# Transformer layer: two feed-forward blocks around latent attention and gated linear attention

A Trainium2 kernel in Tile, and a series of changes to it. Each change is traced through the code, then its result is given.

The kernel runs one layer on two token blocks of 128 rows, with D = 2048. The first feed-forward block opens with 48 loads from `w_open`, taken in three groups of 1, 5 and 10 contraction rows, whose products collect in the PSUM accumulators `pacc` and then in `sums` tiles. SP loads weights, ACT and DVE split them into F32R high and low parts, and PE runs three matmuls per product and token block; of the three groups only the first multiplies fp32 operands directly. Modulation units from `ada_q` are interleaved by `fill`, and `h_tiles` turns each finished pair of columns into the next rows of the left operand. Tiles rotate through tagged slots, tracked reads and writes order the engines, and `issue_after` and `keep_in_program_order` add ordering edges.

## The inputs

The reference program's inputs, by name, type and shape:

~~~text
x: float32 [1, 256, 2048]
c: float32 [1, 2048]
positions: int32 [1, 256]
w_ada: float32 [1, 2048, 18432]
b_ada: float32 [1, 18432]
g_ffn1: float32 [1, 2048]
w1_a: float32 [1, 2048, 5632]
w3_a: float32 [1, 2048, 5632]
w2_a: float32 [1, 5632, 2048]
g_mix: float32 [1, 2048]
w_in: float32 [1, 2048, 8272]
g_q_lat: float32 [1, 512]
w_uq: float32 [1, 512, 1536]
g_qn: float32 [1, 128]
g_qr: float32 [1, 64]
g_kv_lat: float32 [1, 512]
w_ukv: float32 [1, 512, 2048]
g_kn: float32 [1, 128]
g_kr: float32 [1, 64]
w_gk_up: float32 [1, 16, 512]
b_gk: float32 [1, 512]
g_gla: float32 [1, 256]
w_proj_a: float32 [1, 1024, 2048]
w_proj_b: float32 [1, 1024, 2048]
w_out: float32 [1, 2048, 2048]
g_ffn2: float32 [1, 2048]
w1_b: float32 [1, 2048, 5632]
w3_b: float32 [1, 2048, 5632]
w2_b: float32 [1, 5632, 2048]
g_final: float32 [1, 2048]
~~~

## The kernel

This version passes the check below. Parts that the changes do not touch are left out, as marked.

~~~python
import math
from contextlib import ExitStack, nullcontext
import numpy as np
import concourse.bass as bass
import concourse.tile as tile
from concourse import mybir
from concourse._compat import with_exitstack
F32 = mybir.dt.float32
F32R = mybir.dt.float32r
I32 = mybir.dt.int32
AF = mybir.ActivationFunctionType
ALU = mybir.AluOpType
AX = mybir.AxisListType
PSUM = bass.MemoryType.PSUM
P = 128
D = 2048
S = 256
TB = 2
KT = D // P
DFF = 5632
NC_FF = DFF // 512
H = 8
EPS = 1e-6
NEG = -3.0e38
MAGIC = 1.5 * 2.0 ** 23
# ... lines 26 to 28 left out
R_GQR, R_GKR, R_GGLA, R_FREQ = 0, 64, 128, 384
NPRO = 6
GROUPS = (1, 5, 10)
STARTS = [sum(GROUPS[:g]) for g in range(len(GROUPS))]
EVERY = [(c, wi) for c in range(NPRO) for wi in range(2)]
FRONT = [[], EVERY[-4:], EVERY[:4]]
def opening_order():
    slots = []
    for gi, (k0, nk) in enumerate(zip(STARTS, GROUPS)):
        by_row = nk - 2 if gi == len(GROUPS) - 1 else nk
        last = FRONT[gi + 1] if gi + 1 < len(GROUPS) else []
        slots += [(gi, *e, k0 + k) for k in range(by_row) for e in FRONT[gi]]
        slots += [(gi, *e, k0 + k) for e in FRONT[gi] for k in range(by_row, nk)]
        slots += [(gi, *e, k0 + k) for e in EVERY if e not in FRONT[gi] + last for k in range(nk)]
        slots += [(gi, *e, k0 + k) for e in last for k in range(nk)]
    return [slots[q:q + 4] for q in range(0, len(slots), 4)]
@with_exitstack
def layer_kernel(ctx: ExitStack, tc: tile.TileContext, a: dict):
    nc = tc.nc
    PE, ACT, DVE, POOL, SP = nc.tensor, nc.scalar, nc.vector, nc.gpsimd, nc.sync
    const = ctx.enter_context(tc.tile_pool(name="const", bufs=1))
    wk = ctx.enter_context(tc.tile_pool(name="wk", bufs=2, reuse_waits="tile"))
    raws = ctx.enter_context(tc.tile_pool(name="raws", bufs=3, reuse_waits="tile"))
    hl = ctx.enter_context(tc.tile_pool(name="hl", bufs=6, reuse_waits="tile"))
    hTp = ctx.enter_context(tc.tile_pool(name="hTp", bufs=1, reuse_waits="tile"))
    psA = ctx.enter_context(tc.tile_pool(name="psA", bufs=2, space=PSUM, reuse_waits="tile"))
    psB = ctx.enter_context(tc.tile_pool(name="psB", bufs=4, space=PSUM, reuse_waits="tile"))
    def bank(name):
        return psB.tile([P, 512], F32, tag="bank", name=name)
    def acc_tile(name):
        return psA.tile([P, TB, 512], F32, tag="acc", name=name)
    def wkA(name):
        return wk.tile([P, 1024], F32, tag="wA", name=name)
    def wkB(name):
        return wk.tile([P, 1024], F32, tag="wB", name=name)
    x_sb = const.tile([P, TB, D], F32, name="x_sb")
    small = const.tile([P, 604], F32, name="small")
    cT, ident, cols, tri, strict, ind = (small[:, 0:16], small[:, 16:144], small[:, 144:346], small[:, 346:474],
                                         small[:, 474:602], small[:, 602:604])
    mhalf = const.tile([P, 16], F32, name="mhalf")
    POOL.memset(mhalf, -0.5)
    mod = const.tile([P, 144], F32, name="mod")
    rows = const.tile([P, 160], F32, name="rows")
    posi = const.tile([P, TB], I32, name="posi")
    ab = [const.tile([P, 2 * KT], F32, name=f"ab{i}") for i in range(3)]
    def rstd_of(dst, ss, n, width):
        t = wk.tile([P, 16], F32, tag="st", name="var", bufs=4)
        DVE.tensor_scalar(t[:, :width], ss, scalar1=1.0 / n, scalar2=EPS, op0=ALU.mult, op1=ALU.add)
        POOL.tensor_tensor(dst, t[:, :width], mhalf[:, :width], op=ALU.pow)
    def load_unit(ap, width=2048, pool=None):
        raw = pool() if pool else raws.tile([P, 2048], F32, tag="raw", name="raw")
        SP.dma_start(raw[:, :width], ap)
        return raw
    last_cast = [None]
    def split_raw(raw, src_cols, n):
        res = []
        per = max(1, (src_cols // n) // 2)
        k = 0
        while k * n < src_cols:
            w = min(per * n, src_cols - k * n)
            wh = hl.tile([P, 1024], F32R, tag="wh", name="wh")
            wl = hl.tile([P, 1024], F32R, tag="wl", name="wl")
            src = raw[:, k * n:k * n + w]
            last_cast[0] = ACT.copy(wh[:, :w], src)
            DVE.tensor_tensor(wl[:, :w], src, wh[:, :w].bitcast(F32), op=ALU.subtract)
            for q in range(w // n):
                res.append((wh[:, q * n:(q + 1) * n], wl[:, q * n:(q + 1) * n]))
            k += w // n
        return res
    def unit_parts(ap, nkt, n):
        return split_raw(load_unit(ap, nkt * n), nkt * n, n)
    def mm3(out, xh, xl, wh, wl, start, stop):
        PE.matmul(out, xh, wh, start=start, stop=False)
        PE.matmul(out, xh, wl, start=False, stop=False)
        PE.matmul(out, xl, wh, start=False, stop=stop)
    rate = [0.0, 0.0]
    def gemm(acc, units, n=512, tbm=None, mid=None, hook=None):
# ... lines 106 to 109 left out
        def run(tb, parts, i, xs, k0):
            for j, (wh, wl) in enumerate(parts):
                xh, xl = xs(k0 + j, tb)
                out = acc[tb][:, :n] if isinstance(acc, list) else acc[:, tb, :n]
                mm3(out, xh, xl, wh, wl, start=(i + j == 0), stop=(i + j == total - 1))
        for ui, (ap, nkt, k0, xs) in enumerate(units):
# ... lines 116 to 118 left out
            if tbm[0] <= ui < tbm[1]:
                held.append((parts, i, xs, k0))
                run(0, *held[-1])
                if ui == tbm[1] - 1:
                    if mid:
                        mid()
                    for h in held:
                        run(1, *h)
            else:
                for j, part in enumerate(parts):
                    if hook and j > 0 and ui + j / nkt in hook:
                        hook[ui + j / nkt]()
                    for tb in range(TB):
                        run(tb, [part], i + j, xs, k0 + j)
            i += nkt
            rate[1] += rate[0]
            while rate[1] >= 1.0:
                fill(1)
                rate[1] -= 1.0
        if hook and len(units) in hook:
            hook[len(units)]()
    ada_q = []
    last_ada = [None]
    ada_done = set()
    def ada_unit(c_bc, j, kt, pool=None):
        ada_done.add((j, kt))
        raw = load_unit(a["w_ada"][j, kt], pool=pool)
        dst = mod[:, j * 16 + kt:j * 16 + kt + 1]
        last_ada[0] = DVE.scalar_tensor_tensor(out=raw, in0=raw, scalar=1.0, in1=c_bc, op0=ALU.mult,
                                               op1=ALU.mult, accum_out=dst)
    def fill(k):
        while k > 0 and ada_q:
            ada_q.pop(0)()
            k -= 1
    def need(j, kt):
        while (j, kt) not in ada_done:
            fill(1)
    def q_ada(c_bc, j):
        for kt in range(KT):
            ada_q.append(lambda kt=kt: ada_unit(c_bc, j, kt))
    warm = []
    pacc = []
    def keep_warm(n):
        for _ in range(n):
            tc.keep_in_program_order(PE.matmul(warm[0], warm[1], warm[1], start=True, stop=True))
    def load_c(pool, first=False):
        c_bc = pool.tile([P, D], F32, tag="cbc", name="c_bc")
        if not first:
            ACT.dma_start(c_bc, a["c"].to_broadcast([P, D]))
            ACT.activation(c_bc, c_bc, AF.Silu)
            return c_bc
        SP.dma_start(small[:, 0:144], a["small"][:, 0:144])
        ones = hl.tile([P, 1024], F32, tag="wh", name="ones")[:, :P]
        POOL.memset(ones, 1.0)
        warm.extend([pacc[0][:, 0, 0:P], ones])
        ACT.activation(mod[:, 0:16], mhalf, AF.Silu)
        sT = wk.tile([P, 16], F32, tag="st", name="silu_c", bufs=4)
        ACT.activation(sT, cT, AF.Silu)
        keep_warm(6)
        for kg in range(4):
            ps = bank("c_ps")
            for k in range(4):
                tc.keep_in_program_order(
                    PE.transpose(ps[:, k * P:(k + 1) * P], sT[:, kg * 4 + k:kg * 4 + k + 1].broadcast_to([P, P]), ident))
            ACT.copy(c_bc[:, kg * 512:(kg + 1) * 512], ps)
        keep_warm(12)
        return c_bc
    def mod_cols(i, lo, hi, c_g):
        sh, sc = 3 * i * 16, (3 * i + 1) * 16
        need(3 * i, hi - 1)
        need(3 * i + 1, hi - 1)
        t = wk.tile([P, 16], F32, tag="st", name="modt", bufs=4)
        w = hi - lo
        DVE.tensor_tensor(ab[i][:, KT + lo:KT + hi], mod[:, sh + lo:sh + hi],
                          cols[:, C_BADA + sh + lo:C_BADA + sh + hi], op=ALU.add)
        DVE.tensor_tensor(t[:, :w], mod[:, sc + lo:sc + hi],
                          cols[:, C_BADA + sc + lo:C_BADA + sc + hi], op=ALU.add)
        DVE.scalar_tensor_tensor(out=ab[i][:, lo:hi], in0=t[:, :w], scalar=1.0,
                                 in1=cols[:, c_g + lo:c_g + hi], op0=ALU.add, op1=ALU.mult)
    def gate_rows(pool, i, scale, name):
        j = 3 * i + 2
        g = pool.tile([P, D], F32, tag="ring", name=name)
        have = set()
        def cols_of(kg):
            if kg not in have:
                have.add(kg)
                need(j, kg * 4 + 3)
                col = wk.tile([P, 16], F32, tag="st", name="gcol", bufs=4)
                k0 = j * 16 + kg * 4
                DVE.tensor_tensor(col[:, 0:4], mod[:, k0:k0 + 4],
                                  cols[:, C_BADA + k0:C_BADA + k0 + 4], op=ALU.add)
                if scale != 1.0:
                    DVE.tensor_scalar(col[:, 0:4], col[:, 0:4], scalar1=scale, scalar2=None, op0=ALU.mult)
                ps = bank("gate_ps")
                PE.transpose(ps[:4, :P], col[:, 0:4], ident)
                row = wk.tile([4, P], F32, tag="grow", name="gate_row", bufs=1)
                ACT.copy(row, ps[:4, :P])
                dst = a["scratch"][i, kg * 512:(kg + 1) * 512]
                POOL.dma_start(dst.rearrange("(k n) -> k n", k=4), row)
                POOL.dma_start(g[:, kg * 512:(kg + 1) * 512],
                               dst.rearrange("(o n) -> o n", o=1).to_broadcast([P, 512]))
            return g[:, kg * 512:(kg + 1) * 512]
        return cols_of
    ss_t = const.tile([P, TB, 4], F32, name="ss_t")
    rs_t = const.tile([P, TB], F32, name="rs_t")
    def sumsq_chunk(tb, n, eng=ACT, early=False):
        j = hl.tile([P, 1024], F32, tag="wl", name="junk") if early else wkA("junk")
        xv, acc = x_sb[:, tb, n * 512:(n + 1) * 512], ss_t[:, tb, n:n + 1]
        if eng is ACT:
            ACT.activation(j[:, :512], xv, AF.Square, accum_out=acc)
        else:
            DVE.scalar_tensor_tensor(out=j[:, :512], in0=xv, scalar=1.0, in1=xv, op0=ALU.mult,
                                     op1=ALU.mult, accum_out=acc)
    def early_rstd():
        t = wk.tile([P, 16], F32, tag="st", name="ssum", bufs=4)
        DVE.tensor_reduce(t[:, 0:TB], ss_t, axis=AX.X, op=ALU.add)
        DVE.tensor_scalar(t[:, TB:2 * TB], t[:, 0:TB], scalar1=1.0 / D, scalar2=EPS, op0=ALU.mult, op1=ALU.add)
        return POOL.tensor_tensor(rs_t, t[:, TB:2 * TB], mhalf[:, 0:TB], op=ALU.pow)
    def finish_rstd(tb):
        t = wk.tile([P, 16], F32, tag="st", name="ssum", bufs=4)
        DVE.tensor_reduce(t[:, 0:1], ss_t[:, tb, 0:3], axis=AX.X, op=ALU.add)
        DVE.tensor_scalar(t[:, 1:2], t[:, 0:1], scalar1=1.0 / D, scalar2=EPS, op0=ALU.mult, op1=ALU.add)
        DVE.tensor_scalar(t[:, 2:3], ss_t[:, tb, 3:4], scalar1=1.0 / D, scalar2=t[:, 1:2],
                          op0=ALU.mult, op1=ALU.add)
        POOL.tensor_tensor(rs_t[:, tb:tb + 1], t[:, 2:3], mhalf[:, 0:1], op=ALU.pow)
    def new_hT_tb(tb):
        return (hTp.tile([P, KT, P], F32R, tag=f"hTh{tb}", name="hTh"),
                hTp.tile([P, KT, P], F32R, tag=f"hTl{tb}", name="hTl"))
    def next_hT(i):
        hT = []
        def then(tb):
            hT.append(new_hT_tb(tb))
            for kg in range(4):
                with tc.high_priority() if kg == 0 else nullcontext():
                    norm_T(hT, i, tb, kg * 4, 4)
        return hT, then
    def new_hT():
        return [new_hT_tb(tb) for tb in range(TB)]
    def xs_of(hT):
        return lambda k, tb: (hT[tb][0][:, k, :], hT[tb][1][:, k, :])
    def norm_T(hT, i, tb, k0, nk):
        mod_T(hT, i, tb, k0, nk, xn_T(tb, k0, nk))
    last_xn = [None]
    def xn_T(tb, k0, nk, in_order=False):
        w = nk * P
        xn = wkA("xn")
        last_xn[0] = ACT.mul(xn[:, :w], x_sb[:, tb, k0 * P:k0 * P + w], rs_t[:, tb:tb + 1])
        ps = bank("xT")
        for k in range(nk):
            t = PE.transpose(ps[:, k * P:(k + 1) * P], xn[:, k * P:(k + 1) * P], ident)
            if in_order:
                tc.keep_in_program_order(t)
        return ps
    def mod_T(hT, i, tb, k0, nk, ps, early=False):
        w = nk * P
        hf = wkB("hf")
        for k in range(nk):
            kt = k0 + k
            o, s_ = hf[:, k * P:(k + 1) * P], ps[:, k * P:(k + 1) * P]
            if k % 2 == 0 and not early:
                DVE.tensor_scalar(o, s_, scalar1=ab[i][:, kt:kt + 1],
                                  scalar2=ab[i][:, KT + kt:KT + kt + 1], op0=ALU.mult, op1=ALU.add)
            else:
                ACT.activation(o, s_, AF.Identity, scale=ab[i][:, kt:kt + 1],
                               bias=ab[i][:, KT + kt:KT + kt + 1])
        hi = hT[tb][0][:, k0:k0 + nk, :]
        lo = hT[tb][1][:, k0:k0 + nk, :]
        hv = hf[:, :w].rearrange("p (k t) -> p k t", k=nk)
        ACT.copy(hi, hv)
        DVE.tensor_tensor(lo, hv, hi.bitcast(F32), op=ALU.subtract)
    def ffn_act(acc1, acc3):
        s = wkA("silu")
        sv = s.rearrange("p (t n) -> p t n", t=TB)
        ACT.activation(sv, acc1, AF.Silu)
        g = wkB("gact")
        DVE.tensor_tensor(g.rearrange("p (t n) -> p t n", t=TB), acc3, sv, op=ALU.mult)
        return g
    def ffn_gT(g, ring, name):
        gT = ring.tile([P, 2, 4, S], F32R, tag="ring", name=name)
# ... lines 298 to 307 left out
        return gT
    def resid(acc, g, n, tbs, tail=False, then=None):
        with tc.high_priority() if tail and n == 3 else nullcontext():
            resid_ops(acc, g, n, tbs, tail)
        if tail and n == 3:
            for tb in tbs:
                then(tb)
# ... lines 315 to 326 left out
    def add_product(units, g, n, tail, then, tbm, hook=None):
        g(n)
        if tail and n == 3:
            y = [bank("y0"), bank("y1")]
            gemm(y, units, tbm=tbm, mid=lambda: resid(y, g, n, [0], True, then))
            resid(y, g, n, [1], True, then)
        else:
            y = acc_tile("y")
            gemm(y, units, hook=hook)
            resid(y, g, n, [0, 1], tail)
    def ffn_down(w2, chunks, gTs, flush, g, tail, after=None, then=None):
        def xs_g(i):
            return lambda k, tb: (gTs[i][:, 0, k, tb * P:(tb + 1) * P],
                                  gTs[i][:, 1, k, tb * P:(tb + 1) * P])
        for n in range(4):
            add_product([(w2[c, n], 4, 0, xs_g(i)) for i, c in enumerate(chunks)], g, n, tail, then,
                        (len(chunks) - 3, len(chunks)), hook={2: flush} if n == 0 else None)
            if after:
                after(n)
    def up_units(w, c, xs):
        return [(w[kg, c], 4, kg * 4, xs) for kg in range(4)]
    def ffn_up(w1, w3, chunks, ring, xs, first=False):
        gTs, late = [], []
        def flush():
            while late:
                gTs.append(ffn_gT(late.pop(0), ring, "gT"))
        for c in chunks:
            a1 = acc_tile("a1")
            gemm(a1, up_units(w1, c, xs), tbm=(0, 3) if first and c == chunks[0] else None)
            flush()
            a3 = acc_tile("a3")
            gemm(a3, up_units(w3, c, xs))
            late.append(ffn_act(a1, a3))
        return gTs, flush
    ADA_END = 5
    RATE = 0.75
    with tc.tile_pool(name="f1", bufs=1, reuse_waits="tile") as f1, \
            tc.tile_pool(name="f1r", bufs=7, reuse_waits="tile") as f1r:
        raws_of = opening_order()
        last_group = len(GROUPS) - 1
        late, gTs, todo, g_of, silu_of, sums = [], [], [], {}, {}, {}
        n_raw = [0]
        def ramp_raw(ring=None):
            n_raw[0] += 1
            if ring is None:
                ring = n_raw[0] % 4 == 0 and n_raw[0] > 9 and not late and not gTs
            return (f1r.tile([P, 2048], F32, tag="ring", name="raw") if ring else
                    raws.tile([P, 2048], F32, tag="raw", name="raw"))
        pacc.extend([acc_tile("pacc"), acc_tile("pacc")])
        c_bc = load_c(f1, True)
        for kt in range(KT):
            for j in (1, 0):
                ada_q.append(lambda kt=kt, j=j: ada_unit(c_bc, j, kt, ramp_raw))
        n_ada = len(ada_q)
        for j in (2, 3, 4, 5):
            q_ada(c_bc, j)
        n_all = len(ada_q)
        for tb in range(TB):
            SP.dma_start(x_sb[:, tb, :], a["x"][tb])
        hT = new_hT()
        xs = xs_of(hT)
        early = (2, 3, 5, 6, 7, 9, 10, 12)
        marks = [(len(early) - 1, early[-1]), (25, n_ada), (len(raws_of), n_ada + ADA_END)]
        def target(r):
            if r < len(early):
                return early[r]
            for (r0, n0), (r1, n1) in zip(marks, marks[1:]):
                if r <= r1:
                    return n0 + (n1 - n0) * (r - r0) // (r1 - r0)
        xnT, hfs, lows = {}, {}, []
        first_hf = [None]
        h_rows = [(k, 1) for k in range(6)] + [(k, 2) for k in range(6, KT, 2)]
        def x_block(tb, k0):
            ps = xn_T(tb, k0, 4, True)
            for k in range(4):
                xnT[k0 + k, tb] = ps[:, k * P:(k + 1) * P]
            return ps
        def keep_x(tb, k0, ps):
            ACT.copy(x_sb[:, tb, k0 * P:(k0 + 4) * P], ps)
            for k in range(4):
                xnT.pop((k0 + k, tb))
        def h_tiles(known):
            while h_rows:
                k0, n = h_rows[0]
                if any((j, k) not in (known if n > 1 else ada_done) for j in range(2) for k in range(k0, k0 + n)):
                    return
                h_rows.pop(0)
                mod_cols(0, k0, k0 + n, C_GF1)
                hf = wkB("hf") if k0 else hl.tile([P, 1024], F32, tag="wh", name="hf")
                hf = hf[:, :TB * n * P].rearrange("p (t k n) -> p t k n", t=TB, k=n)
                for k in range(n):
                    scale, bias = ab[0][:, k0 + k:k0 + k + 1], ab[0][:, KT + k0 + k:KT + k0 + k + 1]
                    if (k0 + k, 0) in xnT:
                        for tb in range(TB):
                            with tc.issue_after(last_xn[0].ins):
                                first_hf[0] = ACT.activation(hf[:, tb, k], xnT[k0 + k, tb], AF.Identity, scale=scale, bias=bias)
                    else:
                        with tc.issue_after(last_cast[0].ins) if n > 1 else nullcontext():
                            ACT.activation(hf[:, :, k], x_sb[:, :, (k0 + k) * P:(k0 + k + 1) * P], AF.Identity,
                                           scale=scale, bias=bias)
                hfs[k0] = hf
                if k0 >= GROUPS[0]:
                    high_tiles(k0, n, hf)
        def high_tiles(k0, n, hf):
            for tb in range(TB):
                ACT.copy(hT[tb][0][:, k0:k0 + n, :], hf[:, tb])
            lows.append((k0, n, hf))
        def low_tiles():
            while lows:
                k0, n, hf = lows.pop(0)
                for tb in range(TB):
                    DVE.tensor_tensor(hT[tb][1][:, k0:k0 + n, :], hf[:, tb],
                                      hT[tb][0][:, k0:k0 + n, :].bitcast(F32), op=ALU.subtract)
        def pieces(acc):
            if isinstance(acc, list):
                return [(acc[tb].unsqueeze(1), slice(tb, tb + 1)) for tb in range(TB)]
            return [(acc, slice(0, TB))]
        def add_up(r, gi, e):
            c, wi = e
            acc = pacc[slot_of[e]]
            if c not in sums:
                sums[c] = [f1r.tile([P, 2, TB, 512], F32, tag="ring", name=f"sum{c}"), set()]
            dst, have = sums[c]
            if wi in have:
                for p, ts in pieces(acc):
                    DVE.tensor_tensor(dst[:, wi, ts], p, dst[:, wi, ts], op=ALU.add)
                return
            have.add(wi)
            def copies():
                for p, ts in pieces(acc):
                    ACT.copy(dst[:, wi, ts], p)
            if gi:
                todo.append((r + 1, copies))
            else:
                copies()
        def silu(c):
            silu_of[c] = wkA("silu")
            ACT.activation(silu_of[c], sums[c][0][:, 0].rearrange("p t n -> p (t n)"), AF.Silu)
        def glu(c):
            g_of[c] = wkB("gact")
            DVE.tensor_tensor(g_of[c], sums[c][0][:, 1].rearrange("p t n -> p (t n)"), silu_of.pop(c), op=ALU.mult)
        def finished(r, gi, e):
            if gi < last_group and e in FRONT[gi + 1] and e in FRONT_OPEN:
                return
            add_up(r, gi, e)
            free_slots.append(slot_of.pop(e))
            if gi == last_group:
                c, wi = e
                todo.append((r + 1, lambda: glu(c) if wi else silu(c)))
                if wi:
                    late.append(c)
                    if c < NPRO - 1:
                        todo.append((r + 3, lambda: gTs.append(ffn_gT(g_of.pop(c), f1r, "gT"))))
        def do_todo(upto):
            with tc.issue_after(last_cast[0].ins):
                for t in [t for t in todo if t[0] <= upto]:
                    todo.remove(t)
                    t[1]()
        def product(r, gi, e, k, weights):
            first = e not in slot_of
            if first:
                slot_of[e] = free_slots.pop(0)
            acc = pacc[slot_of[e]]
            last = k == STARTS[gi] + GROUPS[gi] - 1
            stop = last and not (gi < last_group and e in FRONT[gi + 1] and e in FRONT_OPEN)
            for tb in range(TB):
                out = acc[tb] if isinstance(acc, list) else acc[:, tb, :]
                if gi == 0:
                    PE.matmul(out, hfs[k][:, tb, 0], weights, start=first, stop=stop)
                else:
                    mm3(out, *xs(k, tb), *weights, start=first, stop=stop)
            if last:
                finished(r, gi, e)
        FRONT_OPEN = FRONT[1][1:] + FRONT[2]
        for tb in range(TB):
            for n in range(4):
                sumsq_chunk(tb, n, ACT if n == 3 or tb + n == 3 else DVE, True)
        pow_ = early_rstd()
        fill(1)
        tc.add_manual_dep(last_ada[0].ins, pow_.ins.name,
                          mybir.DependencyInfo(mybir.DependencyClass.Sync, mybir.DependencyReason.SCHED_ONLY),
                          reason="GpSimd first: it waits while VectorE reads two operands from SBUF")
        fill(1)
        SP.dma_start(small[:, 144:604], a["small"][:, 144:604])
        first = [(k0, tb, x_block(tb, k0)) for k0 in (0, 4) for tb in range(TB)]
        for k0, tb, ps in first[2:]:
            keep_x(tb, k0, ps)
        keep_warm(6)
        x_blocks = [lambda: keep_x(0, 0, first[0][2]), lambda: keep_x(1, 0, first[1][2])]
        x_blocks += [lambda tb=tb, k0=k0: keep_x(tb, k0, x_block(tb, k0)) for k0 in (8, 12) for tb in range(TB)]
        pacc.append([bank("pacc0"), bank("pacc1")])
        slot_of, free_slots = {}, [0, 1, 2]
        x_again = [lambda tb=tb: SP.dma_start(x_sb[:, tb, :], a["x"][tb]) for tb in range(TB)]
        for r, grp in enumerate(raws_of):
            known = set(ada_done)
            fill(int(target(r)) - (n_all - len(ada_q)))
            if r == 0:
                h_tiles(known)
            raw = ramp_raw(True if grp[0][0] == 0 else None)
            SP.dma_start(raw, a["w_open"][r])
            if grp[0][0] == 0:
                weights = [raw[:, q * 512:(q + 1) * 512] for q in range(4)]
            else:
                if grp[0][0] == 1 and len(pacc) < 4:
                    pacc.append([bank("pacc2"), bank("pacc3")])
                    free_slots.insert(0, 3)
                weights = split_raw(raw, 2048, 512)
                do_todo(r)
            if r == 3:
                high_tiles(0, 1, hfs[0])
            low_tiles()
            h_tiles(known)
            assert not h_rows or all(k < h_rows[0][0] for _, _, _, k in grp), (r, grp, h_rows)
            if any(k0 <= k < k0 + n for k0, n, _ in lows for _, _, _, k in grp):
                low_tiles()
            for q, ((gi, c, wi, k), w) in enumerate(zip(grp, weights)):
                product(r, gi, (c, wi), k, w)
                if gi == 0 and x_blocks and q < 3:
                    with tc.issue_after(first_hf[0].ins):
                        x_blocks.pop(0)()
            if not h_rows and x_again:
                x_again.pop(0)()
            if grp[-1][0] == last_group and (c, wi) not in FRONT[-1] and 3 in free_slots:
                free_slots.remove(3)
        do_todo(len(raws_of) + 3)
        with tc.issue_after(last_cast[0].ins):
            ACT.dma_start(posi, a["pos"])
            ACT.dma_start(rows[:, 0:128], a["rows"][:, 0:128].to_broadcast([P, 128]))
            ACT.dma_start(rows[:, 128:160], a["freq"].to_broadcast([P, 32]))
        rate[0] = RATE
        g_row = gate_rows(f1r, 0, 0.5, "ga1")
        ffn_down(a["w2_a"], list(range(NPRO)), gTs, lambda: gTs.append(ffn_gT(g_of.pop(NPRO - 1), f1r, "gT")), g_row, False)
        chunks = range(NPRO, NC_FF)
        gTs, flush = ffn_up(a["w1_a"], a["w3_a"], chunks, f1r, xs)
        mod_cols(1, 0, 16, C_GMX)
        hT, then = next_hT(1)
        ffn_down(a["w2_a"], list(chunks), gTs, flush, g_row, True, after=lambda n: fill(1000 if n == 2 else 0),
                 then=then)
        rate[0] = 0.0
    xs = xs_of(hT)
    def parts_T(dst_hi, dst_lo, src):
        ACT.copy(dst_hi, src)
        DVE.tensor_tensor(dst_lo, src, dst_hi.bitcast(F32), op=ALU.subtract)
    def v3(t, n=512):
        return t.rearrange("p (t n) -> p t n", t=TB)[:, :, :n]
    win = a["w_in"]
    def in_units(i):
        return [(win[kg, i], 4, kg * 4, xs) for kg in range(4)]
    I_KV, I_GA, I_GO, I_H, I_GB = 0, 1, 5, 7, 11
    with tc.tile_pool(name="mx", bufs=1, reuse_waits="tile") as mx:
        m_sb = mx.tile([P, TB, D], F32, name="m_sb")
        oT = lambda name: (mx.tile([P, 8, S], F32R, tag="oTh", name=name + "h"),
                           mx.tile([P, 8, S], F32R, tag="oTl", name=name + "l"))
        with tc.tile_pool(name="mla", bufs=1, reuse_waits="tile") as ml:
            posf = ml.tile([P, TB], F32, name="posf")
# ... lines 582 to 588 left out
            a1r = ml.tile([P, 64], F32R, name="a1r")
# ... lines 590 to 592 left out
            turn, tx, tr = part(2), part(3), part(4)
            def frac(dst, src):
                DVE.tensor_scalar(tr, src, scalar1=MAGIC, scalar2=None, op0=ALU.add)
                DVE.tensor_scalar(tr, tr, scalar1=-MAGIC, scalar2=None, op0=ALU.add)
                DVE.tensor_tensor(dst, src, tr, op=ALU.subtract)
# ... lines 598 to 610 left out
            sn, cs, nsn = tbv(part(5)), tbv(part(6)), tbv(part(7))
            def sin_of(dst):
                DVE.tensor_scalar(tx, turn, scalar1=2.0 * math.pi, scalar2=3.1415925,
                                  op0=ALU.mult, op1=ALU.min)
                DVE.tensor_scalar(tx, tx, scalar1=-3.1415925, scalar2=None, op0=ALU.max)
                ACT.activation(dst.rearrange("p t f -> p (t f)"), tx, AF.Sin)
# ... lines 617 to 625 left out
            for g in (gq, rows[:, 64:128]):
                ta = ml.tile([P, TB, 64], F32, name=f"ta{len(tabs)}")
                tb_ = ml.tile([P, TB, 64], F32, name=f"tb{len(tabs)}")
# ... lines 629 to 635 left out
            gqk = ml.tile([P, 1], F32, name="gqk")
            DVE.scalar_tensor_tensor(out=gqk, in0=cols[:, C_GQN:C_GQN + 1], scalar=scale,
                                     in1=cols[:, C_GKN:C_GKN + 1], op0=ALU.mult, op1=ALU.mult)
            def latent(parts, c_g, name):
                junk = wkA("junk")
                ss = wk.tile([P, 16], F32, tag="st", name="lss", bufs=4)
                rs = ml.tile([P, TB], F32, tag="lrs", name="lrs", bufs=2)
# ... lines 643 to 653 left out
                hi = ml.tile([P, 4, S], F32R, name=name + "h")
                lo = ml.tile([P, 4, S], F32R, name=name + "l")
# ... lines 656 to 686 left out
            q_done, cq = latent([accs[tb][:, :, 0:256] for tb in range(TB)], C_GQL, "cq")
            def rope(dst, src, tab, nh):
                ta, tbb = tab
                t1 = wkA("rp1")[:, :TB * nh * 64].rearrange("p (t h d) -> p t h d", t=TB, h=nh)
                t2 = wkB("rp2")[:, :TB * nh * 64].rearrange("p (t h d) -> p t h d", t=TB, h=nh)
                bc = lambda t, s: t[:, :, s].unsqueeze(2).broadcast_to([P, TB, nh, s.stop - s.start])
                DVE.tensor_tensor(t1, src, bc(ta, slice(0, 64)), op=ALU.mult)
                DVE.tensor_tensor(t2[:, :, :, 0:32], src[:, :, :, 32:64], bc(tbb, slice(0, 32)), op=ALU.mult)
                DVE.tensor_tensor(t2[:, :, :, 32:64], src[:, :, :, 0:32], bc(tbb, slice(32, 64)), op=ALU.mult)
                DVE.tensor_tensor(dst, t1, t2, op=ALU.add)
            glr = mx.tile([P, TB, 16], F32, name="glr")
            junk = wkA("junk")
            kss = wk.tile([P, 16], F32, tag="st", name="kss", bufs=4)
            krs = ml.tile([P, TB], F32, name="krs")
# ... lines 701 to 711 left out
            kpeT = ml.tile([P, S], F32, name="kpeT")
            qpT = ml.tile([P, 2, S], F32, name="qpT")
            POOL.memset(kpeT[64:P], 0.0)
            POOL.memset(qpT[64:P], 0.0)
            def kpe_done():
                ps = bank("kpe_ps")
                for tb in range(TB):
                    PE.transpose(ps[:64, tb * P:(tb + 1) * P], kpe[:, tb, 0, :], ident)
                ACT.copy(kpeT[0:64], ps[:64, :S])
            def gate_a(n, hook):
                acc = acc_tile("ga")
                gemm(acc, in_units(I_GA + n), hook=hook)
                ACT.activation(m_sb[:, :, n * 512:(n + 1) * 512], acc, AF.Sigmoid)
            oa = oT("oa")
            def mla_pair(hp, k_hook):
# ... lines 727 to 734 left out
                kss = wk.tile([P, 16], F32, tag="st", name="kss", bufs=4)
                DVE.tensor_reduce(kss[:, 0:4], sk[:, :512].rearrange("p (g d) -> p g d", g=4),
                                  axis=AX.X, op=ALU.add)
                krs = ml.tile([P, 4], F32, tag="krs2", name="krs2", bufs=2)
# ... lines 739 to 741 left out
                vv = ml.tile([P, TB, 2, 128], F32, tag="vv", name="vv")
# ... lines 743 to 748 left out
                def queries(hook):
# ... lines 750 to 754 left out
                    qss = wk.tile([P, 16], F32, tag="st", name="qss", bufs=4)
# ... lines 756 to 762 left out
                    qrs = ml.tile([P, 8], F32, tag="qrs", name="qrs", bufs=2)
                    rstd_of(qrs[:, 0:4], qss[:, 0:4], 128, 4)
                    rstd_of(qrs[:, 4:8], qss[:, 4:8], 64, 4)
                    qx = ml.tile([P, 1024], F32, tag="qx", name="qx")
# ... lines 767 to 775 left out
                def tr(name, src, w):
                    ps = bank(name)
                    for h in range(2):
                        for tb in range(TB):
                            PE.transpose(ps[:w, h * S + tb * P:h * S + (tb + 1) * P],
                                         src[:, tb, h, :], ident)
                    return ps
                flat = lambda t: t.rearrange("p h t -> p (h t)")
                def keys_T():
                    st["k"] = ml.tile([P, 2, S], F32, tag="kT", name="kT")
                    ACT.copy(flat(st["k"]), tr("kT_ps", kn, P))
                def queries_T():
                    st["q"] = ml.tile([P, 2, S], F32, tag="qT", name="qT")
                    ACT.mul(flat(st["q"]), tr("qT_ps", st["qn"], P), gqk)
                    ACT.copy(flat(qpT[0:64]), tr("qpT_ps", st["qp0"], 64)[:64, :])
                def scores():
                    st["p"] = []
                    for qb in range(2):
                        L = P * (qb + 1)
# ... lines 795 to 802 left out
                        mxs = wk.tile([P, 16], F32, tag="st", name="mxs", bufs=4)
                        DVE.tensor_reduce(mxs[:, 0:2], sv, axis=AX.X, op=ALU.max)
                        DVE.tensor_scalar(mxs[:, 0:2], mxs[:, 0:2], scalar1=-1.0, scalar2=None, op0=ALU.mult)
                        pr = ml.tile([P, 2, L], F32, tag=f"pr{qb}", name="pr")
# ... lines 807 to 813 left out
                def probs_T():
                    p0, p1 = st["p"]
                    st["pT"] = []
                    for h in range(2):
                        ps = bank("pT_ps")
                        PE.transpose(ps[:, 0:128], p0[:, h, 0:128], ident)
                        PE.transpose(ps[:, 128:256], p1[:, h, 0:128], ident)
                        PE.transpose(ps[:, 256:384], p1[:, h, 128:256], ident)
                        pT = wkA("pT")
                        ACT.copy(pT[:, :384], ps[:, :384])
                        st["pT"].append(pT)
                def outputs():
                    for h in range(2):
                        pT = st["pT"][h]
                        po = bank("o_ps")
                        PE.matmul(po[:, 0:S], vv[:, 0, h, :], pT[:, 0:S], start=True, stop=False)
                        PE.matmul(po[:, P:S], vv[:, 1, h, :], pT[:, S:384], start=False, stop=True)
                        parts_T(oa[0][:, hp * 2 + h, :], oa[1][:, hp * 2 + h, :], po[:, :S])
# ... lines 832 to 840 left out
        def o_xs(o):
            return lambda k, tb: (o[0][:, k, tb * P:(tb + 1) * P], o[1][:, k, tb * P:(tb + 1) * P])
# ... lines 843 to 848 left out
        with tc.tile_pool(name="late", bufs=1, reuse_waits="tile") as lt, ExitStack() as ctx2:
# ... lines 850 to 854 left out
            with tc.tile_pool(name="gla", bufs=1, reuse_waits="tile") as gl:
                ggla = gl.tile([P, 256], F32, name="ggla")
                ACT.dma_start(ggla, a["rows"][:, 128:384].to_broadcast([P, 256]))
                wgk = gl.tile([17, 512], F32, name="wgk")
                ACT.dma_start(wgk, a["w_gk"])
                glrT = gl.tile([17, S], F32, name="glrT")
# ... lines 861 to 865 left out
                la = gl.tile([P, TB, 512], F32, name="la")
# ... lines 867 to 875 left out
                dec = gl.tile([P, 16], F32, name="dec")
# ... lines 877 to 882 left out
                G = {}
                def out_gate(i, hook):
                    go = acc_tile("go")
                    gemm(go, in_units(I_GO + i), hook=hook)
                    G[i] = gl.tile([P, TB, 2, 256], F32, tag="G", name="G")
                    ACT.activation(G[i].rearrange("p t h d -> p t (h d)"), go, AF.Silu)
                    Gv = G[i].rearrange("p t h d -> p (t h) d")
                    DVE.tensor_tensor(Gv, Gv, ggla.unsqueeze(1).broadcast_to([P, 4, 256]), op=ALU.mult)
                def gla_head(h, hook):
# ... lines 892 to 905 left out
                    qd = gl.tile([P, TB, P], F32, tag="qd", name="qd")
                    kd = gl.tile([P, TB, P], F32, tag="kd", name="kd")
                    ke = gl.tile([P, TB, P], F32, tag="ke", name="ke")
                    vg = gl.tile([P, TB, 256], F32, tag="vg", name="vg")
# ... lines 910 to 914 left out
                    at = gl.tile([P, TB, P], F32, tag="at", name="at")
                    POOL.memset(at, 0.0)
                    qkT = gl.tile([P, 512], F32, tag="qkT", name="qkT")
                    st = gl.tile([P, 3, 256], F32, tag="st3", name="st3")
# ... lines 919 to 935 left out
                    def scores():
                        ps = bank("at_ps")
                        for tb in range(TB):
                            PE.matmul(ps[:, tb * P:(tb + 1) * P], qkT[:, S + tb * P:S + (tb + 1) * P],
                                      qkT[:, tb * P:(tb + 1) * P], start=True, stop=True)
                        for tb in range(TB):
                            DVE.copy_predicated(at[:, tb], tri.bitcast(I32), ps[:, tb * P:(tb + 1) * P])
                    out = {}
                    def outputs():
# ... lines 945 to 954 left out
                        gss = wk.tile([P, 16], F32, tag="st", name="gss", bufs=4)
                        grs = gl.tile([P, TB], F32, tag="grs", name="grs", bufs=2)
# ... lines 957 to 968 left out
                    def outputs_T():
                        on = out["on"]
                        ps = bank("ob_ps")
                        for k in range(2):
                            for tb in range(TB):
                                PE.transpose(ps[:, k * S + tb * P:k * S + (tb + 1) * P],
                                             on[:, tb * 256 + k * P:tb * 256 + (k + 1) * P], ident)
                        parts_T(ob[0][:, h * 2:h * 2 + 2, :], ob[1][:, h * 2:h * 2 + 2, :],
                                ps.rearrange("p (k t) -> p k t", k=2))
# ... lines 978 to 982 left out
                def gate_b(n, hook=None):
                    acc = acc_tile("gb")
                    gemm(acc, in_units(I_GB + n), hook=hook)
                    sb = wkB("sb")
                    ACT.activation(v3(sb), acc, AF.Sigmoid)
                    return sb
                def proj_b(n, sb):
                    acc = acc_tile("pb")
                    gemm(acc, [(a["w_proj_b"][kg, n], 4, kg * 4, o_xs(ob)) for kg in range(2)])
                    DVE.tensor_tensor(v3(sb), acc, v3(sb), op=ALU.mult)
                    mv = m_sb[:, :, n * 512:(n + 1) * 512]
                    DVE.tensor_tensor(mv, mv, v3(sb), op=ALU.add)
# ... lines 995 to 1001 left out
            def merge_T(kg):
                for tb in range(TB):
                    ps = bank("mT_ps")
                    for k in range(4):
                        PE.transpose(ps[:, k * P:(k + 1) * P],
                                     m_sb[:, tb, (kg * 4 + k) * P:(kg * 4 + k + 1) * P], ident)
                    parts_T(mT[tb][0][:, kg * 4:kg * 4 + 4, :], mT[tb][1][:, kg * 4:kg * 4 + 4, :],
                            ps.rearrange("p (k t) -> p k t", k=4))
# ... lines 1010 to 1014 left out
            lt2 = ctx2.enter_context(tc.tile_pool(name="late2", bufs=1, reuse_waits="tile"))
# ... lines 1016 to 1024 left out
    with tc.tile_pool(name="f2", bufs=1, reuse_waits="tile") as f2, \
            tc.tile_pool(name="f2r", bufs=7, reuse_waits="tile") as f2r:
# ... lines 1027 to 1036 left out
        gfin = f2.tile([P, D], F32, tag="cbc", name="gfin")
        ACT.dma_start(gfin, a["g_final"].to_broadcast([P, D]))
        def scale_g(n):
            if n < 3:
                for tb in range(TB):
                    xv = x_sb[:, tb, n * 512:(n + 1) * 512]
                    DVE.tensor_tensor(xv, xv, gfin[:, n * 512:(n + 1) * 512], op=ALU.mult)
# ... lines 1044 to 1056 left out
def _units(w):
    K, N = w.shape
    return np.ascontiguousarray(
        w.reshape(K // 512, 4, 128, N // 512, 512).transpose(0, 3, 2, 1, 4)
    ).reshape(K // 512, N // 512, 128, 2048)
def _cols(v):
    return v.reshape(-1, 128).T
# ... lines 1064 to 1099 left out
def kernel(**inputs):
# ... lines 1101 to 1104 left out
    aps = {k: nc.dram_tensor(f"in_{k}", v.shape, mybir.dt.from_np(v.dtype), kind="ExternalInput").ap()
           for k, v in arrays.items()}
    aps["out"] = nc.dram_tensor("out", (TB, P, D), F32, kind="ExternalOutput").ap()
    aps["scratch"] = nc.dram_tensor("scratch", (3, D), F32).ap()
# ... lines 1109 to 1113 left out
~~~

## The check

Each version is built for the chip and then run in the instruction-level simulator with its race detector on. The run must end, and the outputs must be finite and agree with the reference within bounds. A version can fail by a data race (a PSUM bank conflict among them), a semaphore race, a deadlock, NaN or inf, wrong values, a read of memory that it has not written, or a refusal by the build. The simulator fills memory that was never written with NaN and refuses most reads of bytes that still belong to an earlier tile. Tile gives a tile its slot at its first write; tiles of one tag take their slots in the order in which the code first writes them, while other ready work may be reordered; a deadlock over slots is found when the kernel is built.

## Change 1, to the kernel above

~~~diff
--- before.py
+++ after.py
@@ -229,11 +229,6 @@
         else:
             DVE.scalar_tensor_tensor(out=j[:, :512], in0=xv, scalar=1.0, in1=xv, op0=ALU.mult,
                                      op1=ALU.mult, accum_out=acc)
-    def early_rstd():
-        t = wk.tile([P, 16], F32, tag="st", name="ssum", bufs=4)
-        DVE.tensor_reduce(t[:, 0:TB], ss_t, axis=AX.X, op=ALU.add)
-        DVE.tensor_scalar(t[:, TB:2 * TB], t[:, 0:TB], scalar1=1.0 / D, scalar2=EPS, op0=ALU.mult, op1=ALU.add)
-        return POOL.tensor_tensor(rs_t, t[:, TB:2 * TB], mhalf[:, 0:TB], op=ALU.pow)
     def finish_rstd(tb):
         t = wk.tile([P, 16], F32, tag="st", name="ssum", bufs=4)
         DVE.tensor_reduce(t[:, 0:1], ss_t[:, tb, 0:3], axis=AX.X, op=ALU.add)
@@ -366,10 +361,10 @@
         last_group = len(GROUPS) - 1
         late, gTs, todo, g_of, silu_of, sums = [], [], [], {}, {}, {}
         n_raw = [0]
-        def ramp_raw(ring=None):
+        def ramp_raw():
             n_raw[0] += 1
-            if ring is None:
-                ring = n_raw[0] % 4 == 0 and n_raw[0] > 9 and not late and not gTs
+            n = n_raw[0]
+            ring = (n % 5 in (2, 4) if n < 10 else n % 4 == 0) and not late and not gTs
             return (f1r.tile([P, 2048], F32, tag="ring", name="raw") if ring else
                     raws.tile([P, 2048], F32, tag="raw", name="raw"))
         pacc.extend([acc_tile("pacc"), acc_tile("pacc")])
@@ -381,8 +376,11 @@
         for j in (2, 3, 4, 5):
             q_ada(c_bc, j)
         n_all = len(ada_q)
+        fill(1)
         for tb in range(TB):
             SP.dma_start(x_sb[:, tb, :], a["x"][tb])
+        fill(1)
+        SP.dma_start(small[:, 144:604], a["small"][:, 144:604])
         hT = new_hT()
         xs = xs_of(hT)
         early = (2, 3, 5, 6, 7, 9, 10, 12)
@@ -394,7 +392,6 @@
                 if r <= r1:
                     return n0 + (n1 - n0) * (r - r0) // (r1 - r0)
         xnT, hfs, lows = {}, {}, []
-        first_hf = [None]
         h_rows = [(k, 1) for k in range(6)] + [(k, 2) for k in range(6, KT, 2)]
         def x_block(tb, k0):
             ps = xn_T(tb, k0, 4, True)
@@ -419,7 +416,7 @@
                     if (k0 + k, 0) in xnT:
                         for tb in range(TB):
                             with tc.issue_after(last_xn[0].ins):
-                                first_hf[0] = ACT.activation(hf[:, tb, k], xnT[k0 + k, tb], AF.Identity, scale=scale, bias=bias)
+                                ACT.activation(hf[:, tb, k], xnT[k0 + k, tb], AF.Identity, scale=scale, bias=bias)
                     else:
                         with tc.issue_after(last_cast[0].ins) if n > 1 else nullcontext():
                             ACT.activation(hf[:, :, k], x_sb[:, :, (k0 + k) * P:(k0 + k + 1) * P], AF.Identity,
@@ -500,20 +497,14 @@
         FRONT_OPEN = FRONT[1][1:] + FRONT[2]
         for tb in range(TB):
             for n in range(4):
-                sumsq_chunk(tb, n, ACT if n == 3 or tb + n == 3 else DVE, True)
-        pow_ = early_rstd()
-        fill(1)
-        tc.add_manual_dep(last_ada[0].ins, pow_.ins.name,
-                          mybir.DependencyInfo(mybir.DependencyClass.Sync, mybir.DependencyReason.SCHED_ONLY),
-                          reason="GpSimd first: it waits while VectorE reads two operands from SBUF")
-        fill(1)
-        SP.dma_start(small[:, 144:604], a["small"][:, 144:604])
-        first = [(k0, tb, x_block(tb, k0)) for k0 in (0, 4) for tb in range(TB)]
-        for k0, tb, ps in first[2:]:
-            keep_x(tb, k0, ps)
-        keep_warm(6)
-        x_blocks = [lambda: keep_x(0, 0, first[0][2]), lambda: keep_x(1, 0, first[1][2])]
-        x_blocks += [lambda tb=tb, k0=k0: keep_x(tb, k0, x_block(tb, k0)) for k0 in (8, 12) for tb in range(TB)]
+                sumsq_chunk(tb, n, DVE if n % 2 else ACT, True)
+            finish_rstd(tb)
+            x_ps = x_block(tb, 0)
+            keep_warm(9)
+            if tb == 0:
+                held = x_ps
+        x_blocks = [lambda: keep_x(0, 0, held), lambda: keep_x(1, 0, x_ps)]
+        x_blocks += [lambda tb=tb, k0=k0: keep_x(tb, k0, x_block(tb, k0)) for k0 in (4, 8, 12) for tb in range(TB)]
         pacc.append([bank("pacc0"), bank("pacc1")])
         slot_of, free_slots = {}, [0, 1, 2]
         x_again = [lambda tb=tb: SP.dma_start(x_sb[:, tb, :], a["x"][tb]) for tb in range(TB)]
@@ -522,7 +513,7 @@
             fill(int(target(r)) - (n_all - len(ada_q)))
             if r == 0:
                 h_tiles(known)
-            raw = ramp_raw(True if grp[0][0] == 0 else None)
+            raw = ramp_raw()
             SP.dma_start(raw, a["w_open"][r])
             if grp[0][0] == 0:
                 weights = [raw[:, q * 512:(q + 1) * 512] for q in range(4)]
@@ -542,8 +533,7 @@
             for q, ((gi, c, wi, k), w) in enumerate(zip(grp, weights)):
                 product(r, gi, (c, wi), k, w)
                 if gi == 0 and x_blocks and q < 3:
-                    with tc.issue_after(first_hf[0].ins):
-                        x_blocks.pop(0)()
+                    x_blocks.pop(0)()
             if not h_rows and x_again:
                 x_again.pop(0)()
             if grp[-1][0] == last_group and (c, wi) not in FRONT[-1] and 3 in free_slots:
~~~

This change takes the opening row statistics per token block with `finish_rstd`, moves two `ada_q` units and the second `small` load earlier, reassigns opening raws between `raws` and `f1r`, and transposes later x blocks inside the loop. Two things are to be checked: whether `psB`'s four slots serve `held`, `x_ps`, `pacc0`, `pacc1` and the later `x_block` calls, and whether `ring` raws and `sums` tiles always find free slots.

`psB` has `bufs=4`, one bank per tile. The four `c_ps` tiles end with `ACT.copy(c_bc[:, kg * 512:(kg + 1) * 512], ps)`. Next in code order come `held` and `x_ps`, then `pacc0` and `pacc1`, first written by the third product of round 0. `keep_x(0, 0, held)` and `keep_x(1, 0, x_ps)` stand after the first two products, so their banks serve the six later `x_block` calls, each ended by its own `keep_x` copy. Eight entries at three pops a round finish in round 2. `pacc2` and `pacc3` take those two banks from round 3.

`f1r` has seven `ring` slots. Raws 2, 4, 7 and 9 go there, each read by one `ada_unit` instruction; from 12 on, every fourth raw does. `sum0` to `sum4` are first written in rounds 0 to 2 and `sum5` in round 8, which leaves one slot, and each ring raw is read before the next is loaded. `(0, 1)` finishes in round 26, where `late.append(c)` ends ring raws. `glu(0)` in round 27 releases `sum0` before the first `ffn_gT` in round 29; later chunks keep that spacing.

Verdict: it passes the check.

Result: the version passed the check.

## Change 2, on top of change 1

~~~diff
--- before.py
+++ after.py
@@ -138,14 +138,13 @@
         if hook and len(units) in hook:
             hook[len(units)]()
     ada_q = []
-    last_ada = [None]
     ada_done = set()
     def ada_unit(c_bc, j, kt, pool=None):
         ada_done.add((j, kt))
         raw = load_unit(a["w_ada"][j, kt], pool=pool)
         dst = mod[:, j * 16 + kt:j * 16 + kt + 1]
-        last_ada[0] = DVE.scalar_tensor_tensor(out=raw, in0=raw, scalar=1.0, in1=c_bc, op0=ALU.mult,
-                                               op1=ALU.mult, accum_out=dst)
+        DVE.scalar_tensor_tensor(out=raw, in0=raw, scalar=1.0, in1=c_bc, op0=ALU.mult,
+                                 op1=ALU.mult, accum_out=dst)
     def fill(k):
         while k > 0 and ada_q:
             ada_q.pop(0)()
@@ -409,8 +408,7 @@
                     return
                 h_rows.pop(0)
                 mod_cols(0, k0, k0 + n, C_GF1)
-                hf = wkB("hf") if k0 else hl.tile([P, 1024], F32, tag="wh", name="hf")
-                hf = hf[:, :TB * n * P].rearrange("p (t k n) -> p t k n", t=TB, k=n)
+                hf = wkB("hf")[:, :TB * n * P].rearrange("p (t k n) -> p t k n", t=TB, k=n)
                 for k in range(n):
                     scale, bias = ab[0][:, k0 + k:k0 + k + 1], ab[0][:, KT + k0 + k:KT + k0 + k + 1]
                     if (k0 + k, 0) in xnT:
~~~

This change removes the `last_ada` record and takes the `hf` tile of row 0 from `wkB` instead of the `wh` tag of `hl`. Two things are to be checked: whether the two `wB` slots suffice while row 0's `hf` stays live until its `high_tiles` and `low_tiles` at round 3, and whether no remaining code reads `last_ada`.

Row 0's `hf` is written in round 0, read by the group-0 matmuls of rounds 0 to 2, and last read in round 3 by `high_tiles(0, 1, hfs[0])` and the `low_tiles()` behind it. `early` allows 2, 3, 5 and 6 units by rounds 0 to 3. Row 1 needs four units, so its `hf` takes the second `wB` slot in round 2. Row 2 needs six, so its `hf` is first written in round 3, after `low_tiles()` has emitted the subtractions of rows 1 and 0, and neither of those waits on row 2. Targets rise by at most two a round and a row needs at least two units, so from round 1 on `h_tiles` makes at most one row or row pair a round, after that round's first `low_tiles()`. Two slots cover this.

`last_ada` was read by the `tc.add_manual_dep(last_ada[0].ins, pow_.ins.name,` statement, which the version it starts from had already dropped. The DVE instruction keeps its operands and `accum_out=dst`, and `mod_cols` takes its result through `mod`, a tracked read after write.

Verdict: it passes the check.

Result: the version passed the check.

## Change 3, on top of change 1

~~~diff
--- before.py
+++ after.py
@@ -229,6 +229,11 @@
         else:
             DVE.scalar_tensor_tensor(out=j[:, :512], in0=xv, scalar=1.0, in1=xv, op0=ALU.mult,
                                      op1=ALU.mult, accum_out=acc)
+    def early_rstd():
+        t = wk.tile([P, 16], F32, tag="st", name="ssum", bufs=4)
+        DVE.tensor_reduce(t[:, 0:TB], ss_t, axis=AX.X, op=ALU.add)
+        DVE.tensor_scalar(t[:, TB:2 * TB], t[:, 0:TB], scalar1=1.0 / D, scalar2=EPS, op0=ALU.mult, op1=ALU.add)
+        return POOL.tensor_tensor(rs_t, t[:, TB:2 * TB], mhalf[:, 0:TB], op=ALU.pow)
     def finish_rstd(tb):
         t = wk.tile([P, 16], F32, tag="st", name="ssum", bufs=4)
         DVE.tensor_reduce(t[:, 0:1], ss_t[:, tb, 0:3], axis=AX.X, op=ALU.add)
@@ -361,10 +366,10 @@
         last_group = len(GROUPS) - 1
         late, gTs, todo, g_of, silu_of, sums = [], [], [], {}, {}, {}
         n_raw = [0]
-        def ramp_raw():
+        def ramp_raw(ring=None):
             n_raw[0] += 1
-            n = n_raw[0]
-            ring = (n % 5 in (2, 4) if n < 10 else n % 4 == 0) and not late and not gTs
+            if ring is None:
+                ring = n_raw[0] % 4 == 0 and n_raw[0] > 9 and not late and not gTs
             return (f1r.tile([P, 2048], F32, tag="ring", name="raw") if ring else
                     raws.tile([P, 2048], F32, tag="raw", name="raw"))
         pacc.extend([acc_tile("pacc"), acc_tile("pacc")])
@@ -376,11 +381,8 @@
         for j in (2, 3, 4, 5):
             q_ada(c_bc, j)
         n_all = len(ada_q)
-        fill(1)
         for tb in range(TB):
             SP.dma_start(x_sb[:, tb, :], a["x"][tb])
-        fill(1)
-        SP.dma_start(small[:, 144:604], a["small"][:, 144:604])
         hT = new_hT()
         xs = xs_of(hT)
         early = (2, 3, 5, 6, 7, 9, 10, 12)
@@ -392,6 +394,7 @@
                 if r <= r1:
                     return n0 + (n1 - n0) * (r - r0) // (r1 - r0)
         xnT, hfs, lows = {}, {}, []
+        first_hf = [None]
         h_rows = [(k, 1) for k in range(6)] + [(k, 2) for k in range(6, KT, 2)]
         def x_block(tb, k0):
             ps = xn_T(tb, k0, 4, True)
@@ -416,7 +419,7 @@
                     if (k0 + k, 0) in xnT:
                         for tb in range(TB):
                             with tc.issue_after(last_xn[0].ins):
-                                ACT.activation(hf[:, tb, k], xnT[k0 + k, tb], AF.Identity, scale=scale, bias=bias)
+                                first_hf[0] = ACT.activation(hf[:, tb, k], xnT[k0 + k, tb], AF.Identity, scale=scale, bias=bias)
                     else:
                         with tc.issue_after(last_cast[0].ins) if n > 1 else nullcontext():
                             ACT.activation(hf[:, :, k], x_sb[:, :, (k0 + k) * P:(k0 + k + 1) * P], AF.Identity,
@@ -513,7 +516,7 @@
             fill(int(target(r)) - (n_all - len(ada_q)))
             if r == 0:
                 h_tiles(known)
-            raw = ramp_raw()
+            raw = ramp_raw(True if grp[0][0] == 0 else None)
             SP.dma_start(raw, a["w_open"][r])
             if grp[0][0] == 0:
                 weights = [raw[:, q * 512:(q + 1) * 512] for q in range(4)]
@@ -533,7 +536,8 @@
             for q, ((gi, c, wi, k), w) in enumerate(zip(grp, weights)):
                 product(r, gi, (c, wi), k, w)
                 if gi == 0 and x_blocks and q < 3:
-                    x_blocks.pop(0)()
+                    with tc.issue_after(first_hf[0].ins):
+                        x_blocks.pop(0)()
             if not h_rows and x_again:
                 x_again.pop(0)()
             if grp[-1][0] == last_group and (c, wi) not in FRONT[-1] and 3 in free_slots:
~~~

This change defines `early_rstd`, restores the `ring` argument of `ramp_raw`, orders `x_blocks` after `first_hf`, and removes two `fill(1)` calls and a `small` load from before the loop. Two things are to be checked: whether `first_hf[0]` holds an instruction before `tc.issue_after` first uses it, and whether `small[:, 144:604]` is written before `cols` and its other views are read.

In round 0 `target(0)` is 2, so `fill` runs units `(1, 0)` and `(0, 0)`, all that row 0 needs. Both `x_block(tb, 0)` calls have already put `(0, 0)` and `(0, 1)` into `xnT`, so `h_tiles(known)` takes the first branch and assigns `first_hf[0]` for each token block. The first `tc.issue_after(first_hf[0].ins)` stands after the first product of the same round, so it finds an instruction.

`load_c` loads `small[:, 0:144]`, which covers `cT` and `ident`. The removed load supplied columns 144 to 603, where `cols` is `small[:, 144:346]`. The code that runs from `load_c` to round 0 is printed in full and writes none of those columns. In round 0 `h_tiles(known)` calls `mod_cols(0, k0, k0 + n, C_GF1)` with `k0` = 0. Its first `DVE.tensor_tensor` reads `cols[:, C_BADA + sh + lo:C_BADA + sh + hi]`. No earlier write exists for a dependency to wait on, so DVE reads bytes of `small` that were never written. Whatever those bytes hold would be added to the shift.

Verdict: it reads memory that it has not written, or goes out of bounds.

Result: the version read memory that it had not written, or went out of bounds.

~~~text
RuntimeError: Attempt to read data for sbuf tensor small_77 (id: 7) accessed memory that's uninitialized
~~~

## Change 4, on top of change 2

~~~diff
--- before.py
+++ after.py
@@ -167,7 +167,7 @@
             ACT.activation(c_bc, c_bc, AF.Silu)
             return c_bc
         SP.dma_start(small[:, 0:144], a["small"][:, 0:144])
-        ones = hl.tile([P, 1024], F32, tag="wh", name="ones")[:, :P]
+        ones = wkA("ones")[:, :P]
         POOL.memset(ones, 1.0)
         warm.extend([pacc[0][:, 0, 0:P], ones])
         ACT.activation(mod[:, 0:16], mhalf, AF.Silu)
@@ -220,8 +220,8 @@
         return cols_of
     ss_t = const.tile([P, TB, 4], F32, name="ss_t")
     rs_t = const.tile([P, TB], F32, name="rs_t")
-    def sumsq_chunk(tb, n, eng=ACT, early=False):
-        j = hl.tile([P, 1024], F32, tag="wl", name="junk") if early else wkA("junk")
+    def sumsq_chunk(tb, n, eng=ACT):
+        j = wkA("junk")
         xv, acc = x_sb[:, tb, n * 512:(n + 1) * 512], ss_t[:, tb, n:n + 1]
         if eng is ACT:
             ACT.activation(j[:, :512], xv, AF.Square, accum_out=acc)
@@ -383,7 +383,7 @@
         hT = new_hT()
         xs = xs_of(hT)
         early = (2, 3, 5, 6, 7, 9, 10, 12)
-        marks = [(len(early) - 1, early[-1]), (25, n_ada), (len(raws_of), n_ada + ADA_END)]
+        marks = [(len(early) - 1, early[-1]), (26, n_ada), (len(raws_of), n_ada + ADA_END)]
         def target(r):
             if r < len(early):
                 return early[r]
@@ -401,10 +401,10 @@
             ACT.copy(x_sb[:, tb, k0 * P:(k0 + 4) * P], ps)
             for k in range(4):
                 xnT.pop((k0 + k, tb))
-        def h_tiles(known):
+        def h_tiles():
             while h_rows:
                 k0, n = h_rows[0]
-                if any((j, k) not in (known if n > 1 else ada_done) for j in range(2) for k in range(k0, k0 + n)):
+                if any((j, k) not in ada_done for j in range(2) for k in range(k0, k0 + n)):
                     return
                 h_rows.pop(0)
                 mod_cols(0, k0, k0 + n, C_GF1)
@@ -416,9 +416,8 @@
                             with tc.issue_after(last_xn[0].ins):
                                 ACT.activation(hf[:, tb, k], xnT[k0 + k, tb], AF.Identity, scale=scale, bias=bias)
                     else:
-                        with tc.issue_after(last_cast[0].ins) if n > 1 else nullcontext():
-                            ACT.activation(hf[:, :, k], x_sb[:, :, (k0 + k) * P:(k0 + k + 1) * P], AF.Identity,
-                                           scale=scale, bias=bias)
+                        ACT.activation(hf[:, :, k], x_sb[:, :, (k0 + k) * P:(k0 + k + 1) * P], AF.Identity,
+                                       scale=scale, bias=bias)
                 hfs[k0] = hf
                 if k0 >= GROUPS[0]:
                     high_tiles(k0, n, hf)
@@ -432,28 +431,22 @@
                 for tb in range(TB):
                     DVE.tensor_tensor(hT[tb][1][:, k0:k0 + n, :], hf[:, tb],
                                       hT[tb][0][:, k0:k0 + n, :].bitcast(F32), op=ALU.subtract)
-        def pieces(acc):
+        def pieces(e):
+            acc = pacc[slot_of[e]]
             if isinstance(acc, list):
                 return [(acc[tb].unsqueeze(1), slice(tb, tb + 1)) for tb in range(TB)]
             return [(acc, slice(0, TB))]
-        def add_up(r, gi, e):
+        def add_up(e):
             c, wi = e
-            acc = pacc[slot_of[e]]
             if c not in sums:
                 sums[c] = [f1r.tile([P, 2, TB, 512], F32, tag="ring", name=f"sum{c}"), set()]
             dst, have = sums[c]
-            if wi in have:
-                for p, ts in pieces(acc):
+            for p, ts in pieces(e):
+                if wi in have:
                     DVE.tensor_tensor(dst[:, wi, ts], p, dst[:, wi, ts], op=ALU.add)
-                return
+                else:
+                    ACT.copy(dst[:, wi, ts], p)
             have.add(wi)
-            def copies():
-                for p, ts in pieces(acc):
-                    ACT.copy(dst[:, wi, ts], p)
-            if gi:
-                todo.append((r + 1, copies))
-            else:
-                copies()
         def silu(c):
             silu_of[c] = wkA("silu")
             ACT.activation(silu_of[c], sums[c][0][:, 0].rearrange("p t n -> p (t n)"), AF.Silu)
@@ -463,7 +456,7 @@
         def finished(r, gi, e):
             if gi < last_group and e in FRONT[gi + 1] and e in FRONT_OPEN:
                 return
-            add_up(r, gi, e)
+            add_up(e)
             free_slots.append(slot_of.pop(e))
             if gi == last_group:
                 c, wi = e
@@ -495,7 +488,7 @@
         FRONT_OPEN = FRONT[1][1:] + FRONT[2]
         for tb in range(TB):
             for n in range(4):
-                sumsq_chunk(tb, n, DVE if n % 2 else ACT, True)
+                sumsq_chunk(tb, n, DVE if n % 2 else ACT)
             finish_rstd(tb)
             x_ps = x_block(tb, 0)
             keep_warm(9)
@@ -507,10 +500,9 @@
         slot_of, free_slots = {}, [0, 1, 2]
         x_again = [lambda tb=tb: SP.dma_start(x_sb[:, tb, :], a["x"][tb]) for tb in range(TB)]
         for r, grp in enumerate(raws_of):
-            known = set(ada_done)
             fill(int(target(r)) - (n_all - len(ada_q)))
             if r == 0:
-                h_tiles(known)
+                h_tiles()
             raw = ramp_raw()
             SP.dma_start(raw, a["w_open"][r])
             if grp[0][0] == 0:
@@ -524,7 +516,7 @@
             if r == 3:
                 high_tiles(0, 1, hfs[0])
             low_tiles()
-            h_tiles(known)
+            h_tiles()
             assert not h_rows or all(k < h_rows[0][0] for _, _, _, k in grp), (r, grp, h_rows)
             if any(k0 <= k < k0 + n for k0, n, _ in lows for _, _, _, k in grp):
                 low_tiles()
~~~

This change moves `ones` and the early `junk` tiles to `wkA`, drops `known` from `h_tiles`, shifts a fill mark to 26, and makes first `add_up` copies immediate. Two things are to be checked: whether `junk` and `xn` always get a `wA` slot while `ones` lives until the last `keep_warm`, and whether `h_tiles` produces each row before the products that use it.

`ones` is the first `wA` tile and is read by every `keep_warm`, the last being `keep_warm(9)` for block 1. The other slot serves, in code order, four `junk` tiles, an `xn`, four `junk` tiles and an `xn`. A `junk` tile ends with the instruction that writes it. `xn` needs `rs_t` from the four sums before it and ends with its four transposes. Block 1's transposes need no `wA` slot but this second one, and the last `keep_warm(9)` follows them, so nothing on this path waits for `ones` to be released.

Row k needs 2k + 2 units. `early` completes rows 1 to 5 in rounds 2, 3, 5, 6 and 7, and group 1 first uses them in rounds 3 to 7. After that `target(r)` is 12 + 20(r - 7)//19. The pairs from row 6 need 16, 20, 24, 28 and 32 units, reached in rounds 11, 15, 19, 23 and 26; their first uses are in rounds 18, 20, 22, 24 and 26. In round 26 `fill`, `h_tiles()` and the second `low_tiles()` all precede the products.

Verdict: it passes the check.

Result: the version passed the check.
